# Weight streaming: the staging ring of raw weights is regrouped from four slots of two K-steps to two slots of four, with its loads, semaphores and waits

A Trainium2 kernel in raw Bass, reviewed for correctness before it was run.

## The reference

~~~python
import jax, jax.numpy as jnp
from jax import lax
import numpy as np
D_MODEL = 4096
BATCH = 1
SEQ = 256
DEPTH = 1
CHUNK = 64
WINDOW = 128
WIN_CHUNKS = WINDOW // CHUNK
ATTN_HEAD_DIM = 128
ATTN_Q_HEADS = D_MODEL // 256
ATTN_KV_HEADS = ATTN_Q_HEADS // 4
ATTN_WIDTH = ATTN_Q_HEADS * ATTN_HEAD_DIM
KV_WIDTH = ATTN_KV_HEADS * ATTN_HEAD_DIM
HGRN_HEADS = D_MODEL // 256
HGRN_EXPAND = 128
HGRN_HEAD_V = 128
HGRN_WIDTH = HGRN_HEADS * HGRN_EXPAND
HGRN_V_WIDTH = HGRN_HEADS * HGRN_HEAD_V
SPLITS = (ATTN_WIDTH, KV_WIDTH, KV_WIDTH, ATTN_WIDTH,
          HGRN_WIDTH, HGRN_WIDTH, HGRN_V_WIDTH, HGRN_V_WIDTH,
          D_MODEL, D_MODEL)
N_IN = int(sum(SPLITS))
SPLIT_POINTS = tuple(int(p) for p in np.cumsum(SPLITS)[:-1])
EPS = 1e-6
kernel_name = "hybrid_swa_sink_hgrn2_gated_merge"
def rmsnorm(x, gain):
    xf = x.astype(jnp.float32)
    y = xf * lax.rsqrt(jnp.mean(xf * xf, axis=-1, keepdims=True) + EPS)
    return (y * gain.astype(jnp.float32)).astype(x.dtype)
def _band(t, n_chunks):
    parts = [jnp.pad(t, ((0, 0), (j, 0), (0, 0), (0, 0), (0, 0)))[:, :n_chunks]
             for j in range(WIN_CHUNKS - 1, -1, -1)]
    return jnp.concatenate(parts, axis=2)
def window_sink_attention(q, k, v, sinks):
    B, S, _ = q.shape
    n_chunks = S // CHUNK
    grp = ATTN_Q_HEADS // ATTN_KV_HEADS
    qc = q.reshape(B, n_chunks, CHUNK, ATTN_KV_HEADS, grp, ATTN_HEAD_DIM)
    kb = _band(k.reshape(B, n_chunks, CHUNK, ATTN_KV_HEADS, ATTN_HEAD_DIM), n_chunks)
    vb = _band(v.reshape(B, n_chunks, CHUNK, ATTN_KV_HEADS, ATTN_HEAD_DIM), n_chunks)
    scale = ATTN_HEAD_DIM ** -0.5
    scores = jnp.einsum('bnckgd,bnmkd->bnkgcm', qc, kb).astype(jnp.float32) * scale
    shift = jnp.repeat(jnp.arange(WIN_CHUNKS - 1, -1, -1), CHUNK)
    valid = (jnp.arange(n_chunks)[:, None] - shift[None, :]) >= 0
    scores = jnp.where(valid[None, :, None, None, None, :], scores, -jnp.inf)
    sink = sinks.astype(jnp.float32).reshape(1, 1, ATTN_KV_HEADS, grp, 1, 1)
    m = jnp.maximum(jnp.max(scores, axis=-1, keepdims=True), sink)
    p = jnp.exp(scores - m)
    p = p / (jnp.sum(p, axis=-1, keepdims=True) + jnp.exp(sink - m))
    o = jnp.einsum('bnkgcm,bnmkd->bnckgd', p.astype(v.dtype), vb)
    return o.reshape(B, S, ATTN_WIDTH)
def hgrn2_chunkwise(q, f, i, lb):
    B, S, _ = q.shape
    n_chunks = S // CHUNK
    qf = jax.nn.silu(q.astype(jnp.float32))
    fg = lb + (1.0 - lb) * jax.nn.sigmoid(f.astype(jnp.float32))
    kf = 1.0 - fg
    gf = jnp.log(fg)
    vf = i.astype(jnp.float32)
    def to_chunks(t, d):
        return t.reshape(B, n_chunks, CHUNK, HGRN_HEADS, d).transpose(1, 0, 3, 2, 4)
    causal = jnp.tril(jnp.ones((CHUNK, CHUNK), dtype=bool))
    def step(state, xs):
        qc, kc, gc, vc = xs
        G = jnp.cumsum(gc, axis=2)
        diff = G[:, :, :, None, :] - G[:, :, None, :, :]
        decay = jnp.exp(jnp.where(causal[:, :, None], diff, -jnp.inf))
        attn = jnp.einsum('bhtk,bhsk,bhtsk->bhts', qc, kc, decay)
        o = (jnp.einsum('bhts,bhsv->bhtv', attn, vc)
             + jnp.einsum('bhtk,bhkv->bhtv', qc * jnp.exp(G), state))
        G_last = G[:, :, -1:, :]
        state = (jnp.exp(G_last[:, :, 0, :])[..., None] * state
                 + jnp.einsum('bhsk,bhsv->bhkv', kc * jnp.exp(G_last - G), vc))
        return state, o
    s0 = jnp.zeros((B, HGRN_HEADS, HGRN_EXPAND, HGRN_HEAD_V), jnp.float32)
    _, o = lax.scan(step, s0, (to_chunks(qf, HGRN_EXPAND), to_chunks(kf, HGRN_EXPAND),
                               to_chunks(gf, HGRN_EXPAND), to_chunks(vf, HGRN_HEAD_V)))
    return o.transpose(1, 0, 3, 2, 4).reshape(B, S, HGRN_HEADS, HGRN_HEAD_V)
def setup_inputs(seed: int = 0) -> dict:
    key = jax.random.key(seed)
    ks = jax.random.split(key, 10)
    f32 = jnp.float32
    x = jax.random.normal(ks[0], (BATCH, SEQ, D_MODEL), f32)
    norm_gain = 1.0 + 0.02 * jax.random.normal(ks[1], (DEPTH, D_MODEL), f32)
    w_in = jax.random.normal(ks[2], (DEPTH, D_MODEL, N_IN), f32) * D_MODEL ** -0.5
    attn_sinks = 0.5 * jax.random.normal(ks[3], (DEPTH, ATTN_Q_HEADS), f32)
    lb_logits = jax.random.normal(ks[4], (DEPTH + 1, HGRN_WIDTH), f32)
    hgrn_norm_gain = 1.0 + 0.02 * jax.random.normal(ks[5], (DEPTH, HGRN_V_WIDTH), f32)
    w_up_attn = jax.random.normal(ks[6], (DEPTH, ATTN_WIDTH, D_MODEL), f32) * ATTN_WIDTH ** -0.5
    w_up_hgrn = jax.random.normal(ks[7], (DEPTH, HGRN_V_WIDTH, D_MODEL), f32) * HGRN_V_WIDTH ** -0.5
    w_out = jax.random.normal(ks[8], (DEPTH, D_MODEL, D_MODEL), f32) * D_MODEL ** -0.5
    final_norm_gain = 1.0 + 0.02 * jax.random.normal(ks[9], (D_MODEL,), f32)
    return {"x": x, "norm_gain": norm_gain, "w_in": w_in, "attn_sinks": attn_sinks,
            "lb_logits": lb_logits, "hgrn_norm_gain": hgrn_norm_gain,
            "w_up_attn": w_up_attn, "w_up_hgrn": w_up_hgrn, "w_out": w_out,
            "final_norm_gain": final_norm_gain}
def reference(x, norm_gain, w_in, attn_sinks, lb_logits, hgrn_norm_gain,
              w_up_attn, w_up_hgrn, w_out, final_norm_gain):
    B, S, _ = x.shape
    lower_bounds = jnp.cumsum(jax.nn.softmax(lb_logits.astype(jnp.float32), axis=0), axis=0)
    for l in range(DEPTH):
        h = rmsnorm(x, norm_gain[l])
        proj = jnp.einsum('bsd,dn->bsn', h, w_in[l])
        qa, ka, va, za, qb, fb, ib, zb, ga, gb = jnp.split(proj, SPLIT_POINTS, axis=-1)
        a = window_sink_attention(qa, ka, va, attn_sinks[l]) * jax.nn.silu(za)
        ob = hgrn2_chunkwise(qb, fb, ib, lower_bounds[l])
        ob = ob * lax.rsqrt(jnp.mean(ob * ob, axis=-1, keepdims=True) + EPS)
        ob = ob.reshape(B, S, HGRN_V_WIDTH) * hgrn_norm_gain[l].astype(jnp.float32)
        b = ob.astype(x.dtype) * jax.nn.silu(zb)
        y = (jax.nn.sigmoid(ga) * jnp.einsum('bsc,cd->bsd', a, w_up_attn[l])
             + jax.nn.sigmoid(gb) * jnp.einsum('bsc,cd->bsd', b, w_up_hgrn[l]))
        x = x + jnp.einsum('bsd,de->bse', y, w_out[l])
    return rmsnorm(x, final_norm_gain)
_drawn_inputs = setup_inputs
def setup_inputs(seed=0):
    import zlib
    import numpy as np
    out = dict(_drawn_inputs(seed))
    spreads = {}
    factors = {'norm_gain': 5.871, 'attn_sinks': 8.0, 'hgrn_norm_gain': 8.0, 'final_norm_gain': 2.81}
    for name, (base, spread) in spreads.items():
        noise = np.random.default_rng([zlib.crc32(name.encode()), seed]).standard_normal(out[name].shape)
        drawn = base * np.exp(spread * noise) if base else spread * noise
        out[name] = __import__('jax').numpy.asarray(drawn.astype(out[name].dtype))
    for name, factor in factors.items():
        out[name] = (out[name] * factor).astype(out[name].dtype)
    return out
~~~

## The kernel before

This version passed the check below.

Parts that the change does not touch are left out, as marked.

~~~python
from contextlib import ExitStack
import concourse.bass as bass
from concourse import mybir
P = 128
F32 = mybir.dt.float32
F32R = mybir.dt.float32r
ALU = mybir.AluOpType
ACT = mybir.ActivationFunctionType
AX = mybir.AxisListType
AX_X = AX.X
SEQ = 256
TT = SEQ // P
D = 4096
KT = D // P
HD = 128
HEADS = 16
KVH = 4
GH = 4
GROUPS = HEADS // GH
CHUNK = 64
CHUNKS = SEQ // CHUNK
BLK = GH * HD
WID = HEADS * HD
UT = WID // P
NB = D // BLK
EPS = 1e-6
SCALE = float(HD) ** -0.5
C_QA, C_KA, C_VA, C_ZA = 0, WID, WID + KVH * HD, WID + 2 * KVH * HD
C_QB = C_ZA + WID
C_FB, C_IB, C_ZB = C_QB + WID, C_QB + 2 * WID, C_QB + 3 * WID
C_GA = C_ZB + WID
C_GB = C_GA + D
HALVES = [P // 2 >> i for i in range(7)]
NL = len(HALVES)
INNER = range(1, NL - 1)
L_G = len(INNER)
L_END = L_G + 1
L_X = L_END + 1
SEEN = P + CHUNK
NEAR = P + P // 2
T_LEV = 0
T_DIAG = T_LEV + NL * P // 2
T_AM = T_DIAG + P
T_SCAN = T_AM + P + SEEN
T_ID = T_SCAN + SEQ
T_MEAN = T_ID + P
T_ALL = T_MEAN + P
X_CUTS = [0, 512, 1536, 2560, D]
SQ = 512
SQ_N = D // SQ
SQ_AT = [4 + 3 * i for i in range(SQ_N)]
FINAL = [0, BLK] + [D - BLK - i * 2 * BLK for i in (2, 1, 0)] + [D]
RING = 4
N_HG = GROUPS * 4 * KT
N_KV = N_HG + 2 * KT
N_AT = N_KV + GROUPS * 2 * KT
N_GATE = 2 * KT + 2 * UT
N_MERGE = N_AT + NB * N_GATE
LEVEL_ARGS = [22, 23, 24, 25, 26]
Y_AT = [0, 2] + [GH * (j - 1) for j in range(2, NB)]
def count(base, per=0, it=0):
    def c(k=0, unit=1):
        if isinstance(it, int):
            return (base + per * it + k) // unit
        assert per % unit == 0
        return it * (per // unit) + (base + k) // unit
    return c
def build(nc, x, norm_gain, w_in, attn_sinks, lb_logits, hgrn_norm_gain, w_up_attn, w_up_hgrn,
          w_out, final_norm_gain, tables, out):
    ctx = ExitStack()
    with ctx:
        def sb(name, shape, dt=F32):
            return ctx.enter_context(nc.sbuf_tensor(name, shape, dt))
        def sem(name):
            return ctx.enter_context(nc.semaphore(name))
        raw = sb("raw", [P, RING, 2, BLK])
        w_hi = sb("w_hi", [P, RING, BLK], F32R)
        w_lo = sb("w_lo", [P, RING, BLK], F32R)
        h_hi = sb("h_hi", [P, KT, SEQ], F32R)
        h_lo = sb("h_lo", [P, KT, SEQ], F32R)
        region_base = nc.sbuf_base
        sb("branch_region", [P, 4 * UT * SEQ])
        proj_base = nc.sbuf_base
        sb("proj_region", [P, NB * GH * SEQ])
        k_att = sb("k_att", [P, GH, SEQ])
        v_att = sb("v_att", [P, TT, BLK])
        tab = sb("tab", [P, T_ALL])
        vec = sb("vec", [P, 80])
        lb = sb("lb", [P, HEADS])
        oml = sb("oml", [P, HEADS])
        sink = sb("sink", [P, HEADS])
        ssq = sb("ssq", [P, TT, NB])
        small = sb("small", [P, 16])
        sums = sb("sums", [P, TT, SQ_N])
        eps_t = sb("eps_t", [P, 1])
        def at(base, name, shape, dt=F32):
            n = 4
            for s in shape[1:]:
                n *= s
            return nc.alloc_sbuf_tensor_at(name, shape, dt, offset=base), base + n
# ... lines 101 to 122 left out
        fgain, q = at(q, "fgain", [P, D])
        sq_o, q = at(q, "sq_o", [P, BLK])
        proj, _ = at(proj_base, "proj", [P, NB, GH * SEQ])
        sq_x, q = at(proj_base, "sq_x", [P, SQ])
        sq_v, q = at(q, "sq_v", [P, SQ])
        q = proj_base + 4 * 4 * GH * SEQ
        s_sb, q = at(q, "s_sb", [P, P + SEQ])
        p_t, q = at(q, "p_t", [P, 3, P])
        qw, q = at(q, "qw", [P, SEQ])
        aa, q = at(q, "aa", [P, TT, HD])
        mx, q = at(q, "mx", [P, 8])
        negm, q = at(q, "negm", [P, 8])
        rowsum, q = at(q, "rowsum", [P, 8])
        esink, q = at(q, "esink", [P, 8])
        den, q = at(q, "den", [P, 8])
        rden, q = at(q, "rden", [P, 8])
        turn_a, q = at(q, "turn_a", [P, TT, BLK])
        assert q <= proj_base + 4 * NB * GH * SEQ
        sig_b = k_att[:, :, :].rearrange("p h t -> p (h t)").rearrange("p (t n) -> p t n", t=TT)
        y_row = v_att
        acc = ctx.enter_context(nc.psum_tensor("acc", [P, 2, 2 * BLK], F32))
        lev = ctx.enter_context(nc.psum_tensor("lev", [P, 2 * 512], F32))
        mis = ctx.enter_context(nc.psum_tensor("mis", [P, 512], F32))
        outp = ctx.enter_context(nc.psum_tensor("outp", [P, 512], F32))
        w_landed = [sem(f"w_landed{i}") for i in range(RING)]
        hi_ready = sem("hi_ready")
        lo_ready = sem("lo_ready")
        pe_done = sem("pe_done")
        tile0_done = sem("tile0_done")
        ident_in, tab_in, vec_in, sink_in = sem("ident_in"), sem("tab_in"), sem("vec_in"), sem("sink_in")
        x_landed = [sem(f"x_landed{i}") for i in range(len(X_CUTS) - 1)]
        eps_set = sem("eps_set")
        xsq, xsq_v = sem("xsq"), sem("xsq_v")
        xs_sum, xs_root, xs_rs = sem("xs_sum"), sem("xs_root"), sem("xs_rs")
        x_tr, h_hi_done, h_lo_done = sem("x_tr"), sem("h_hi_done"), sem("h_lo_done")
        vec_tr, vec_ready = sem("vec_tr"), sem("vec_ready")
        lb_chain, lb_exp, lb_ready = sem("lb_chain"), sem("lb_exp"), sem("lb_ready")
        sig_f_done = sem("sig_f_done")
        staged, turned = sem("staged"), sem("turned")
        silu_done, i_copied, kv_copied, qa_copied = sem("silu_done"), sem("i_copied"), sem("kv_copied"), sem("qa_copied")
        fg_done, kf_done, ln_done, g_done = sem("fg_done"), sem("kf_done"), sem("ln_done"), sem("g_done")
        dec_args, dec_done, dec_mul = sem("dec_args"), sem("dec_done"), sem("dec_mul")
        levels_done, cross_done, cross_copied = sem("levels_done"), sem("cross_done"), sem("cross_copied")
        ends_used, masked, att_done = sem("ends_used"), sem("masked"), sem("att_done")
        ho_done, osq_done, root_done, rs_done = sem("ho_done"), sem("osq_done"), sem("root_done"), sem("rs_done")
        bb_done, bb_tr, b_hi_done, b_lo_done = sem("bb_done"), sem("bb_tr"), sem("b_hi_done"), sem("b_lo_done")
        qw_done, score_done, s_masked, mx_done, negm_done = sem("qw_done"), sem("score_done"), sem("s_masked"), sem("mx_done"), sem("negm_done")
        unseen_zero = sem("unseen_zero")
        p_exp, den_done, rden_done = sem("p_exp"), sem("den_done"), sem("rden_done")
# ... lines 172 to 187 left out
        def level_scores(t, i):
            half = P // 2
            if i == 0:
                o = mis[:, t * half:(t + 1) * half]
            elif i in INNER:
                o = lev[:, t * 512 + (i - 1) * half:t * 512 + i * half]
            else:
                o = near_scores(t)[:, P:NEAR]
            return o.rearrange("p (c m) -> p c m", m=HALVES[i])
        def late_half(ap, i):
            return ap.rearrange("p (c two m) -> p c two m", two=2, m=HALVES[i])[:, :, 1, :]
        def near_scores(t):
            return lev[:, (t + 1) * 512 - NEAR:(t + 1) * 512]
        spots = [lev[:, 0:512], lev[:, 512:1024], mis[:, :], outp[:, :]]
        def heads(slot):
            return proj[:, bass.ds(slot, 1), :].rearrange("p one (h t) -> p (one h) t", h=GH)
        def flat(slot):
            return proj[:, bass.ds(slot, 1), :].rearrange("p one n -> p (one n)")
        def rows(slot):
            return proj[:, bass.ds(slot, 1), :].rearrange("p one (t n) -> p (one t) n", t=TT)
        def hinted(engine, end):
            return nc.Fori(1, end, engines=(engine.engine,), hint_back_edge=True)
        def x_piece(col):
            return next(i for i in range(len(X_CUTS) - 1) if X_CUTS[i] <= col < X_CUTS[i + 1])
        block = ctx.enter_context(nc.Block())
        @block.sync
        def _(sp):
            sp.dma_start(vrow[0:32, :], norm_gain.rearrange("a (c p) -> (a c) p", p=P)).then_inc(vec_in, 16)
            sp.dma_start(tab[:, T_ID:], tables[:, T_ID:]).then_inc(ident_in, 16)
            def load_x(i):
                cols = slice(X_CUTS[i], X_CUTS[i + 1])
                sp.dma_start(x_in[:, :, cols], x_rows[:, :, cols]).then_inc(x_landed[i], 16)
            def load_steps(n, w, col, steps, first=0):
                with sp.Fori(0, steps // (2 * RING)) as c:
                    for r in range(RING):
                        sp.wait_ge(lo_ready, c * (2 * RING) + n(2 * r - 2 * RING + 2))
                        sp.dma_start(raw[:, r, :, :], w[:, bass.ds(c * (2 * RING) + (first + 2 * r), 2), bass.ds(col, BLK)]
                                     ).then_inc(w_landed[r], 16)
            def load_first(w, col):
                for r in range(RING):
                    load_x(r)
                    sp.dma_start(raw[:, r, :, :], w[:, 2 * r:2 * r + 2, bass.ds(col, BLK)]).then_inc(w_landed[r], 16)
                sp.dma_start(tab[:, 0:T_ID], tables[:, 0:T_ID]).then_inc(tab_in, 16)
                with sp.Fori(1, KT // (2 * RING)) as c:
                    for r in range(RING):
                        sp.wait_ge(lo_ready, c * (2 * RING) + (2 * r - 2 * RING + 2))
                        sp.dma_start(raw[:, r, :, :], w[:, bass.ds(c * (2 * RING) + 2 * r, 2), bass.ds(col, BLK)]
                                     ).then_inc(w_landed[r], 16)
            load_first(w_in_r, C_FB)
            for b, c0 in ((1, C_QB), (2, C_IB), (3, C_ZB)):
                load_steps(count(b * KT), w_in_r, c0, KT)
            with sp.Fori(1, GROUPS) as g:
                for b, c0 in enumerate((C_FB, C_QB, C_IB, C_ZB)):
                    load_steps(count(b * KT, 4 * KT, g), w_in_r, g * BLK + c0, KT)
            load_steps(count(N_HG), w_in_r, C_KA, KT)
            load_steps(count(N_HG + KT), w_in_r, C_VA, KT)
            with sp.Fori(0, GROUPS) as g:
                for b, c0 in enumerate((C_QA, C_ZA)):
                    load_steps(count(N_KV + b * KT, 2 * KT, g), w_in_r, g * BLK + c0, KT)
            with sp.Fori(0, NB) as j:
                load_steps(count(N_AT, N_GATE, j), w_in_r, j * BLK + C_GA, KT)
                load_steps(count(N_AT + KT, N_GATE, j), w_in_r, j * BLK + C_GB, KT)
                load_steps(count(N_AT + 2 * KT, N_GATE, j), w_ua_r, j * BLK, UT)
                load_steps(count(N_AT + 2 * KT + UT, N_GATE, j), w_uh_r, j * BLK, UT)
            fgain_rows = final_norm_gain.rearrange("(a d) -> a d", a=1).broadcast_to([P, D])
            def load_tail(n, par):
                cols = bass.ds(n * BLK, BLK)
                sp.dma_start(xr[:, :, cols], x_rows[:, :, cols]).then_inc(xr_in[par], 16)
                sp.dma_start(fgain[:, cols], fgain_rows[:, cols]).then_inc(xr_in[par], 16)
            load_steps(count(N_MERGE), w_out_r, 0, KT // 2)
            sp.wait_ge(pe_done, N_MERGE)
            load_tail(0, 0)
            load_steps(count(N_MERGE + KT // 2), w_out_r, 0, KT // 2, first=KT // 2)
            load_tail(1, 1)
            load_steps(count(N_MERGE + KT), w_out_r, BLK, KT)
            with sp.Fori(1, NB // 2) as m:
                for b in range(2):
                    load_tail(m * 2 + b, b)
                    load_steps(count(N_MERGE + b * KT, 2 * KT, m), w_out_r, m * (2 * BLK) + b * BLK, KT)
            for i in range(len(FINAL) - 1):
                cols = slice(FINAL[i], FINAL[i + 1])
                for t, fin in enumerate((fin_0, fin_1)):
                    sp.wait_ge(fin, i + 1)
                    sp.dma_start(out_rows[:, t, cols], xr[:, t, cols]).then_inc(stored, 16)
            sp.wait_ge(stored, (len(FINAL) - 1) * TT * 16)
        @block.tensor
        def _(pe):
            def step_r(n, k, par, l_hi, l_lo, kt, last, free, rows_done=None):
                s = k % RING
                if kt == 0 and free is not None:
                    pe.wait_ge(*free)
                outs = [(acc[:, par, t * BLK:(t + 1) * BLK], slice(t * P, (t + 1) * P)) for t in range(TT)]
                pe.wait_ge(hi_ready, n(k + 1))
                for o, tok in outs:
                    nc.tensor.matmul(o, l_hi[:, kt, tok], w_hi[:, s, :], start=kt == 0, stop=False)
                    nc.tensor.matmul(o, l_lo[:, kt, tok], w_hi[:, s, :], start=False, stop=False)
                pe.wait_ge(lo_ready, n(k + 1))
                for t, (o, tok) in enumerate(outs):
                    m = nc.tensor.matmul(o, l_hi[:, kt, tok], w_lo[:, s, :], start=False, stop=last)
                    if last and t == 0 and rows_done is not None:
                        m.then_inc(rows_done, 1)
# ... lines 289 to 327 left out
            def attn_scores(k, hd, g):
                if k == 13:
                    pe.wait_ge(qw_done, hd(1))
                    keys = k_att[:, bass.ds(g, 1), :].rearrange("p one t -> p (one t)")
                    nc.tensor.matmul(lev[:, 0:P], qw[:, 0:P], keys[:, 0:P], start=True, stop=True)
                    nc.tensor.matmul(lev[:, P:P + SEEN], qw[:, P:SEQ], keys[:, SEQ - SEEN:], start=True, stop=True).then_inc(score_done, 1)
            def attn_side(k, hd, g):
# ... lines 335 to 340 left out
                if k == 8:
                    pe.wait_ge(pt_copied, hd(1))
                    pe.wait_ge(kv_copied, 2)
                    vh = v_att[:, :, bass.ds(g * HD, HD)]
                    nc.tensor.matmul(outp[:, 0:P], p_t[:, 0, :], vh[:, 0, :], start=True, stop=True)
                    nc.tensor.matmul(outp[:, P:SEQ], p_t[:, 1, :], vh[:, 0, :], start=True, stop=False)
# ... lines 347 to 367 left out
            def hgrn_group(n, g, hd, nt, prev_slot, side):
                before = [(i_copied, g), (silu_done, g * 2), (sig_f_done, g + 1), (silu_done, g * 2 + 1)]
                for b in range(4):
                    free = before[b] if side or b >= 2 else None
                    for k in range(KT):
# ... lines 373 to 378 left out
                        if side:
                            hgrn_side(k, lambda i, b=b: hd(b + i), prev_slot, b, g)
                        elif b == 0 and k % 2 == 0 and k // 2 + 3 < KT // 2:
                            input_pair(k // 2 + 3)
            for p in range(3):
                input_pair(p)
            hgrn_group(count(0), 0, None, count(0), 4, False)
            with hinted(pe, GROUPS) as g:
                hgrn_group(count(0, 4 * KT, g), g, count(-GH, GH, g), count(0, 2, g), ((g + 1) % 2) * 4, True)
            last_set = ((GROUPS - 1) % 2) * 4
# ... lines 389 to 400 left out
            def attn_blocks(n, hd, g, nt):
                before = [(qa_copied, g + 1), (silu_done, g + (2 * GROUPS + 1))]
                for b in range(2):
                    for k in range(KT):
# ... lines 405 to 409 left out
                        attn_scores(k % 16, lambda i, u=kk // 16: hd(u + 1 + i), g if kk < 48 else g + 1)
            with hinted(pe, GROUPS) as g:
                attn_blocks(count(N_KV, 2 * KT, g), count(-GH, GH, g), g - 1, count(2 * GROUPS + 1, 1, g))
            def y_turn(j):
# ... lines 414 to 429 left out
                if side:
                    pe.wait_ge(a_lo_done, HEADS)
                    pe.wait_ge(b_lo_done, HEADS)
                for k in range(UT):
                    step_r(n, 2 * KT + k, 0, a_hi, a_lo, k, k == UT - 1, (sig_a_done, j + 1))
                for k in range(UT):
                    step_r(n, 2 * KT + UT + k, 1, b_hi, b_lo, k, k == UT - 1, (sig_b_done, j + 1))
            merge(count(N_AT), 0, True)
            with hinted(pe, NB) as j:
                merge(count(N_AT, N_GATE, j), j, False)
            def project(n, before, first):
                for b in range(2):
                    for k in range(KT):
                        if first and b == 0 and k % GH == 0:
                            pe.wait_ge(y_lo_done, k // GH + 1)
                        step_r(n, b * KT + k, b, h_hi, h_lo, k, k == KT - 1, before[b], tile0_done)
                        if first and b == 0 and k == 8:
                            y_turn(NB - 1)
            project(count(N_MERGE), [(ya_done, NB), (yb_part, NB)], True)
            with hinted(pe, NB // 2) as m:
                project(count(N_MERGE, 2 * KT, m), [(res_done, m * 4 - 2), (res_done, m * 4)], False)
        @block.scalar
        def _(act):
            def round_step(n, k, fresh=False):
                if k % 2 == 0:
                    act.wait_ge(w_landed[(k // 2) % RING], (n(k, 2 * RING) + 1) * 16)
                if not (fresh and k < RING):
                    act.wait_ge(pe_done, n(k - RING + 1))
                nc.scalar.activation(w_hi[:, k % RING, :], raw[:, (k // 2) % RING, k % 2, :], ACT.Copy).then_inc(hi_ready, 1)
            def scaled(rows_sb, par, func):
                for t in range(TT):
                    m = nc.scalar.activation(rows_sb[:, t, :], acc[:, par, t * BLK:(t + 1) * BLK], func, scale=small[:, 8 + t:9 + t])
                return m
            def stage(rows_sb, par, n_end, func):
                act.wait_ge(pe_done, n_end)
                scaled(rows_sb, par, func).then_inc(staged, 1)
            def hgrn_epilogue(b, par, n_end, slot):
                if b == 2:
                    act.wait_ge(pe_done, n_end)
                    scaled(rows(slot + 2), par, ACT.Copy).then_inc(i_copied, 1)
                elif b == 3:
                    act.wait_ge(pe_done, n_end)
                    scaled(rows(slot + 3), par, ACT.Silu).then_inc(silu_done, 1)
                else:
                    stage(turn_h, par, n_end, ACT.Sigmoid if b == 0 else ACT.Silu)
            def hgrn_turned(b, par, n_turned, slot):
                if b < 2:
                    act.wait_ge(turned, n_turned)
                    nc.scalar.activation(flat(slot + b), acc[:, par, :], ACT.Copy).then_inc(sig_f_done if b == 0 else silu_done, 1)
            def hgrn_ahead(k, hd):
                if k == 20:
                    act.wait_ge(fg_done, hd(1))
                    nc.scalar.activation(gl[:, :], fg[:, :], ACT.Ln).then_inc(ln_done, 1)
# ... lines 483 to 486 left out
            def hgrn_side(k, hd, groups, slot, b):
                if k == 13:
                    act.wait_ge(cross_done, hd(1))
                    nc.scalar.activation(cross[:, :], outp[:, SEQ:SEQ + P], ACT.Copy).then_inc(cross_copied, 1)
                if k == 24:
                    act.wait_ge(ho_done, hd(1))
# ... lines 493 to 498 left out
                if k == 31:
                    act.wait_ge(bb_tr, hd(1))
                    nc.scalar.activation(b_hi[:, bass.ds(hd(0), 1), :].rearrange("p one t -> p (one t)"), mis[:, 0:SEQ], ACT.Copy,
                                         scale=vec[:, bass.ds(hd(64), 1)]).then_inc(b_hi_done, 1)
            def attn_side(k, hd):
                if k == 5:
                    act.wait_ge(negm_done, hd(1))
                    cuts = (slice(0, P), slice(P + SEQ - SEEN, P + SEQ))
                    for t in range(TT):
                        nc.scalar.activation(s_sb[:, cuts[t]], s_sb[:, cuts[t]], ACT.Exp, bias=negm[:, t:t + 1],
                                             accum_out=rowsum[:, t:t + 1])
                    nc.scalar.activation(esink[:, 0:TT], negm[:, 0:TT], ACT.Exp, bias=sink[:, bass.ds(hd(0), 1)]).then_inc(p_exp, 1)
                if k == 9:
                    act.wait_ge(p_tr, hd(1))
                    nc.scalar.activation(p_t[:, :, :], mis[:, 0:3 * P].rearrange("p (i t) -> p i t", i=3), ACT.Copy).then_inc(pt_copied, 1)
                if k == 15:
                    act.wait_ge(aa_tr, hd(1))
                    nc.scalar.activation(a_hi[:, bass.ds(hd(0), 1), :].rearrange("p one t -> p (one t)"), lev[:, 512:512 + SEQ], ACT.Copy
                                         ).then_inc(a_hi_done, 1)
            def attn_load(k, g, qslot, b):
                if k == 12:
                    nc.scalar.activation(qw[:, :], heads(qslot)[:, b, :], ACT.Copy, scale=SCALE).then_inc(qw_done, 1)
            act.dma_start(vrow[32:64, :], lb_logits.rearrange("a (c p) -> (a c) p", p=P)).then_inc(vec_in, 16)
            act.dma_start(vrow[64:80, :], hgrn_norm_gain.rearrange("a (c p) -> (a c) p", p=P)).then_inc(vec_in, 16)
# ... lines 523 to 532 left out
            def input_pair(p):
                act.wait_ge(x_tr, p + 1)
                for i in range(2):
                    kt = 2 * p + i
                    m = nc.scalar.activation(h_hi[:, kt, :], spots[p % 4][:, i * SEQ:(i + 1) * SEQ], ACT.Copy, scale=vec[:, kt:kt + 1])
                m.then_inc(h_hi_done, 1)
            input_pair(0)
            round_step(count(0), 0, fresh=True)
            round_step(count(0), 1, fresh=True)
            def hgrn_group(n, hd, g, nt, slot, prev_slot, side, first=False):
                for b in range(4):
                    for k in range(KT):
                        kk = b * KT + k
                        if first and b == 0 and k % 2 == 0 and k // 2 + 1 < KT // 2:
                            input_pair(k // 2 + 1)
                        if first and b == 0:
                            if k + 2 < KT:
                                round_step(n, k + 2, fresh=True)
                            if k in SQ_AT:
                                x_squares(SQ_AT.index(k))
# ... lines 553 to 556 left out
                        else:
                            round_step(n, kk)
                        if first and b == 1 and k == 4:
                            act.wait_ge(sink_in, 16)
                            act.wait_ge(xs_rs, 1)
                            act.wait_ge(lb_chain, 2)
                            nc.scalar.activation(lbw[:, 0:32], lbw[:, 0:32], ACT.Exp).then_inc(lb_exp, 1)
                        if k == 12 and not (first and b == 0):
                            pb = (b - 1) % 4
                            hgrn_epilogue(pb, pb % 2, n(b * KT), slot if b else prev_slot)
                        if k == 21 and not (first and b == 0):
                            hgrn_turned((b - 1) % 4, (b - 1) % 2, nt(b), slot if b else prev_slot)
                        if side:
                            hgrn_side(k, lambda i, b=b: hd(b + i), g, prev_slot, b)
                        if side or b == 3:
                            hgrn_ahead(k, lambda i, b=b: hd(b + 1 + i))
            hgrn_group(count(0), count(-GH, GH, 0), 0, count(0), 0, 4, False, first=True)
            with hinted(act, GROUPS) as g:
                hgrn_group(count(0, 4 * KT, g), count(-GH, GH, g), g, count(0, 2, g), (g % 2) * 4, ((g + 1) % 2) * 4, True)
            last_set = ((GROUPS - 1) % 2) * 4
            n = count(N_HG)
            for b in range(4):
                for k in range(KT):
# ... lines 580 to 582 left out
                    if k == 12:
                        if b == 0:
                            hgrn_epilogue(3, 1, n(0), last_set)
                        elif b == 1:
                            stage(turn_h, 0, n(KT), ACT.Copy)
                        elif b == 2:
                            act.wait_ge(pe_done, n(2 * KT))
                            scaled(v_att, 1, ACT.Copy).then_inc(kv_copied, 1)
                        else:
                            stage(turn_h, 0, n(3 * KT), ACT.Copy)
                    if k == 21:
                        if b == 1:
                            act.wait_ge(turned, 2 * GROUPS + 1)
                            nc.scalar.activation(k_att[:, :, :], acc[:, 0, :].rearrange("p (h t) -> p h t", h=GH), ACT.Copy).then_inc(kv_copied, 1)
                        elif b == 3:
                            act.wait_ge(turned, 2 * GROUPS + 2)
                            nc.scalar.activation(flat(0), acc[:, 0, :], ACT.Copy).then_inc(qa_copied, 1)
                    hgrn_side(k, lambda i, b=b: (GROUPS - 1) * GH + b + i, GROUPS, last_set, b)
                    if b < 3:
                        hgrn_ahead(k, lambda i, b=b: (GROUPS - 1) * GH + b + 1 + i)
                    elif k >= 16:
                        attn_load(k % 16, 0, 0, 0)
            with hinted(act, GROUPS) as g:
                n = count(N_KV, 2 * KT, g)
                nt = count(2 * GROUPS + 1, 1, g)
                hd = count(-GH, GH, g)
                for b in range(2):
                    for k in range(KT):
# ... lines 611 to 617 left out
                        if k == 7 and b == 1:
                            stage(turn_a, 0, n(KT), ACT.Copy)
                        if k == 12 and b == 1:
                            act.wait_ge(turned, nt(1))
                            nc.scalar.activation(flat((g % 2) * 2), acc[:, 0, :], ACT.Copy).then_inc(qa_copied, 1)
                        attn_side(k % 16, lambda i, u=kk // 16: hd(u + i))
                        if kk < 48:
# ... lines 625 to 627 left out
            def y_copy(j):
                act.wait_ge(y_turned, j + 1)
                nc.scalar.activation(flat(j), lev[:, :], ACT.Copy).then_inc(y_back, 1)
            def merge(n, j, side):
                for k in range(N_GATE):
# ... lines 633 to 651 left out
            merge(count(N_AT), 0, True)
            with hinted(act, NB) as j:
                merge(count(N_AT, N_GATE, j), j, False)
            def project(n, first, a):
                for b in range(2):
                    for k in range(KT):
                        if first and b == 0 and k in Y_AT:
                            j = Y_AT.index(k)
                            act.wait_ge(y_back, j + 1)
                            nc.scalar.activation(h_hi[:, j * GH:(j + 1) * GH, :], heads(j), ACT.Copy).then_inc(y_hi_done, 1)
                        round_step(n, b * KT + k)
                        if first and b == 0 and k == 12:
                            y_copy(NB - 1)
                        if k == 6 and not (first and b == 0):
                            squares(a(b - 1))
            def squares(i):
                for t in range(TT):
                    act.wait_ge(res_done, i * 2 + (t + 1))
                    m = nc.scalar.activation(sq_o[:, :], xr[:, t, bass.ds(i * BLK, BLK)], ACT.Square,
                                             accum_out=ssq[:, t, bass.ds(i, 1)])
                    m.then_inc(rsq_done, 1)
                    act.wait_ge(rsq_done, i * 2 + (t + 1))
            project(count(N_MERGE), True, count(0))
            with hinted(act, NB // 2) as m:
                project(count(N_MERGE, 2 * KT, m), False, count(0, 2, m))
            nc.scalar.activation(small[:, 6:7], eps_t[:, :], ACT.Sqrt)
            squares(NB - 1)
            act.wait_ge(fs_sum, 1)
            nc.scalar.activation(small[:, 2:4], small[:, 0:2], ACT.Sqrt, scale=1.0 / D, bias=eps_t[:, :]).then_inc(fs_root, 1)
            act.wait_ge(fs_rs, 1)
            act.wait_ge(gained, NB - 1)
            for i in range(len(FINAL) - 2):
                cols = slice(FINAL[i], FINAL[i + 1])
                nc.scalar.activation(xr[:, 1, cols], xr[:, 1, cols], ACT.Copy, scale=small[:, 5:6]).then_inc(fin_1, 1)
        @block.vector
        def _(dve):
            def rest_step(n, k):
                dve.wait_ge(hi_ready, n(k + 1))
                nc.vector.tensor_tensor(w_lo[:, k % RING, :], raw[:, (k // 2) % RING, k % 2, :],
                                        w_hi[:, k % RING, :].bitcast(F32), ALU.subtract).then_inc(lo_ready, 1)
            def hgrn_ahead(k, hd, f_count, slot, b):
                if k == 18:
                    dve.wait_ge(sig_f_done, f_count)
                    dve.wait_ge(lb_ready, 2)
                    f = heads(slot)[:, b, :]
                    nc.vector.tensor_scalar(fg[:, :], f, oml[:, bass.ds(hd(0), 1)], lb[:, bass.ds(hd(0), 1)], ALU.mult, ALU.add).then_inc(fg_done, 1)
                    dve.wait_ge(fg_done, hd(1))
                    nc.vector.tensor_scalar(kf[:, :], fg[:, :], -1.0, 1.0, ALU.mult, ALU.add).then_inc(kf_done, 1)
                if k == 21:
                    dve.wait_ge(ln_done, hd(1))
                    nc.vector.tensor_tensor_scan(g_view, tab[:, T_SCAN:T_SCAN + SEQ], gl[:, :], 0.0, ALU.mult, ALU.add).then_inc(g_done, 1)
                if k in LEVEL_ARGS:
                    i = LEVEL_ARGS.index(k) + 1
                    if i == 1:
                        dve.wait_ge(g_done, hd(1))
                    m = HALVES[i]
                    gv = g_view.rearrange("p (c two m) -> p c two m", two=2, m=m)
                    dv = decay[:, i - 1, :].rearrange("p (c two m) -> p c two m", two=2, m=m)
                    mid = gv[:, :, 0, m - 1:m].broadcast_to([P, SEQ // (2 * m), m])
                    nc.vector.tensor_tensor(dv[:, :, 0, :], mid, gv[:, :, 0, :], ALU.subtract)
                    last = nc.vector.tensor_tensor(dv[:, :, 1, :], gv[:, :, 1, :], mid, ALU.subtract)
                    if i == 4:
                        last.then_inc(dec_args, 1)
# ... lines 715 to 719 left out
            def hgrn_side(k, hd, z_count, slot, b):
# ... lines 721 to 773 left out
                if k == 31:
                    dve.wait_ge(b_hi_done, hd(1))
                    hi = b_hi[:, bass.ds(hd(0), 1), :].rearrange("p one t -> p (one t)").bitcast(F32)
                    nc.vector.scalar_tensor_tensor(b_lo[:, bass.ds(hd(0), 1), :].rearrange("p one t -> p (one t)"), mis[:, 0:SEQ],
                                                   vec[:, bass.ds(hd(64), 1)], hi, ALU.mult, ALU.subtract).then_inc(b_lo_done, 1)
            def attn_side(k, hd, z_count, zslot, b):
                cuts = (slice(0, P), slice(P + SEQ - SEEN, P + SEQ))
# ... lines 781 to 785 left out
                if k == 3:
# ... lines 787 to 789 left out
                    dve.wait_ge(mx_done, hd(1))
                    nc.vector.tensor_scalar(negm[:, 0:TT], mx[:, 0:TT], sink[:, bass.ds(hd(0), 1)], -1.0, ALU.max, ALU.mult
                                            ).then_inc(negm_done, 1)
                if k == 6:
# ... lines 794 to 805 left out
                if k == 15:
                    dve.wait_ge(a_hi_done, hd(1))
                    hi = a_hi[:, bass.ds(hd(0), 1), :].rearrange("p one t -> p (one t)").bitcast(F32)
                    nc.vector.tensor_tensor(a_lo[:, bass.ds(hd(0), 1), :].rearrange("p one t -> p (one t)"), lev[:, 512:512 + SEQ], hi,
                                            ALU.subtract).then_inc(a_lo_done, 1)
            nc.vector.memset(eps_t[:, :], EPS).then_inc(eps_set, 1)
# ... lines 812 to 849 left out
            def hgrn_group(n, hd, g, slot, prev_slot, side):
                for b in range(4):
                    for k in range(KT):
# ... lines 853 to 876 left out
                        if b == 3:
                            hgrn_ahead(k, lambda i: hd(GH + i), g + 1, slot, 0)
                        elif side:
                            hgrn_ahead(k, lambda i, b=b: hd(b + 1 + i), g, prev_slot, b + 1)
            hgrn_group(count(0), count(-GH, GH, 0), 0, 0, 4, False)
# ... lines 882 to 932 left out
            def apply_gain(i):
# ... lines 934 to 936 left out
                nc.vector.tensor_tensor(xr[:, :, cols], xr[:, :, cols], gv, ALU.mult).then_inc(gained, 1)
            def project(n, first, a):
                for b in range(2):
                    for k in range(KT):
# ... lines 941 to 974 left out
_INS = ["x", "norm_gain", "w_in", "attn_sinks", "lb_logits", "hgrn_norm_gain", "w_up_attn", "w_up_hgrn",
# ... lines 976 to 994 left out
def kernel(**inputs):
# ... lines 996 to 1001 left out
    for name in _INS:
        a = _np.ascontiguousarray(inputs[name])
        arrays[f"in_{name}_dram"] = a
        args.append(nc.dram_tensor(f"in_{name}_dram", a.shape, _mybir.dt.from_np(a.dtype), kind="ExternalInput").ap())
    arrays["tables_dram"] = constant_tables(_np)
    args.append(nc.dram_tensor("tables_dram", (P, T_ALL), _mybir.dt.float32, kind="ExternalInput").ap())
    args.append(nc.dram_tensor("out_0_dram", (1, SEQ, D), _mybir.dt.float32, kind="ExternalOutput").ap())
# ... lines 1009 to 1012 left out
~~~

## The change

The kernel streams every weight matrix through the staging buffer `raw`, and this version doubles the size of each steady-state weight DMA from two K-steps to four (1 MiB instead of 512 KiB) to spread the fixed DMA cost over more bytes. The buffer keeps its size: it becomes two slots of four steps, each with its own `w_landed` semaphore. The very first fill still goes in two-step pieces, interleaved with the pieces of `x`, so that the first matmuls need not wait for a whole slot. The ACT and DVE steps index `raw` by the new grouping, and the landing waits count the one extra DMA that each slot receives at the start.

~~~diff
--- before.py
+++ after.py
@@ -50,8 +50,10 @@
 SQ_N = D // SQ
 SQ_AT = [4 + 3 * i for i in range(SQ_N)]
 FINAL = [0, BLK] + [D - BLK - i * 2 * BLK for i in (2, 1, 0)] + [D]
 RING = 4
+LOAD = 4
+LOADS = 2
 N_HG = GROUPS * 4 * KT
 N_KV = N_HG + 2 * KT
 N_AT = N_KV + GROUPS * 2 * KT
 N_GATE = 2 * KT + 2 * UT
@@ -72,9 +74,9 @@
         def sb(name, shape, dt=F32):
             return ctx.enter_context(nc.sbuf_tensor(name, shape, dt))
         def sem(name):
             return ctx.enter_context(nc.semaphore(name))
-        raw = sb("raw", [P, RING, 2, BLK])
+        raw = sb("raw", [P, LOADS, LOAD, BLK])
         w_hi = sb("w_hi", [P, RING, BLK], F32R)
         w_lo = sb("w_lo", [P, RING, BLK], F32R)
         h_hi = sb("h_hi", [P, KT, SEQ], F32R)
         h_lo = sb("h_lo", [P, KT, SEQ], F32R)
@@ -143,9 +145,9 @@
         acc = ctx.enter_context(nc.psum_tensor("acc", [P, 2, 2 * BLK], F32))
         lev = ctx.enter_context(nc.psum_tensor("lev", [P, 2 * 512], F32))
         mis = ctx.enter_context(nc.psum_tensor("mis", [P, 512], F32))
         outp = ctx.enter_context(nc.psum_tensor("outp", [P, 512], F32))
-        w_landed = [sem(f"w_landed{i}") for i in range(RING)]
+        w_landed = [sem(f"w_landed{i}") for i in range(LOADS)]
         hi_ready = sem("hi_ready")
         lo_ready = sem("lo_ready")
         pe_done = sem("pe_done")
         tile0_done = sem("tile0_done")
@@ -217,22 +219,23 @@
             def load_x(i):
                 cols = slice(X_CUTS[i], X_CUTS[i + 1])
                 sp.dma_start(x_in[:, :, cols], x_rows[:, :, cols]).then_inc(x_landed[i], 16)
             def load_steps(n, w, col, steps, first=0):
-                with sp.Fori(0, steps // (2 * RING)) as c:
-                    for r in range(RING):
-                        sp.wait_ge(lo_ready, c * (2 * RING) + n(2 * r - 2 * RING + 2))
-                        sp.dma_start(raw[:, r, :, :], w[:, bass.ds(c * (2 * RING) + (first + 2 * r), 2), bass.ds(col, BLK)]
+                with sp.Fori(0, steps // (LOADS * LOAD)) as c:
+                    for r in range(LOADS):
+                        sp.wait_ge(lo_ready, c * (LOADS * LOAD) + n((r + 1 - LOADS) * LOAD))
+                        sp.dma_start(raw[:, r, :, :], w[:, bass.ds(c * (LOADS * LOAD) + (first + r * LOAD), LOAD), bass.ds(col, BLK)]
                                      ).then_inc(w_landed[r], 16)
             def load_first(w, col):
-                for r in range(RING):
-                    load_x(r)
-                    sp.dma_start(raw[:, r, :, :], w[:, 2 * r:2 * r + 2, bass.ds(col, BLK)]).then_inc(w_landed[r], 16)
+                for i in range(LOADS * LOAD // 2):
+                    load_x(i)
+                    r, half = i // 2, 2 * (i % 2)
+                    sp.dma_start(raw[:, r, half:half + 2, :], w[:, 2 * i:2 * i + 2, bass.ds(col, BLK)]).then_inc(w_landed[r], 16)
                 sp.dma_start(tab[:, 0:T_ID], tables[:, 0:T_ID]).then_inc(tab_in, 16)
-                with sp.Fori(1, KT // (2 * RING)) as c:
-                    for r in range(RING):
-                        sp.wait_ge(lo_ready, c * (2 * RING) + (2 * r - 2 * RING + 2))
-                        sp.dma_start(raw[:, r, :, :], w[:, bass.ds(c * (2 * RING) + 2 * r, 2), bass.ds(col, BLK)]
+                with sp.Fori(1, KT // (LOADS * LOAD)) as c:
+                    for r in range(LOADS):
+                        sp.wait_ge(lo_ready, c * (LOADS * LOAD) + (r + 1 - LOADS) * LOAD)
+                        sp.dma_start(raw[:, r, :, :], w[:, bass.ds(c * (LOADS * LOAD) + r * LOAD, LOAD), bass.ds(col, BLK)]
                                      ).then_inc(w_landed[r], 16)
             load_first(w_in_r, C_FB)
             for b, c0 in ((1, C_QB), (2, C_IB), (3, C_ZB)):
                 load_steps(count(b * KT), w_in_r, c0, KT)
@@ -450,13 +453,17 @@
                 project(count(N_MERGE, 2 * KT, m), [(res_done, m * 4 - 2), (res_done, m * 4)], False)
         @block.scalar
         def _(act):
             def round_step(n, k, fresh=False):
-                if k % 2 == 0:
-                    act.wait_ge(w_landed[(k // 2) % RING], (n(k, 2 * RING) + 1) * 16)
+                r = (k // LOAD) % LOADS
+                if fresh and k < LOADS * LOAD:
+                    if k % 2 == 0:
+                        act.wait_ge(w_landed[r], (k % LOAD // 2 + 1) * 16)
+                elif k % LOAD == 0:
+                    act.wait_ge(w_landed[r], (n(k, LOADS * LOAD) + 2) * 16)
                 if not (fresh and k < RING):
                     act.wait_ge(pe_done, n(k - RING + 1))
-                nc.scalar.activation(w_hi[:, k % RING, :], raw[:, (k // 2) % RING, k % 2, :], ACT.Copy).then_inc(hi_ready, 1)
+                nc.scalar.activation(w_hi[:, k % RING, :], raw[:, (k // LOAD) % LOADS, k % LOAD, :], ACT.Copy).then_inc(hi_ready, 1)
             def scaled(rows_sb, par, func):
                 for t in range(TT):
                     m = nc.scalar.activation(rows_sb[:, t, :], acc[:, par, t * BLK:(t + 1) * BLK], func, scale=small[:, 8 + t:9 + t])
                 return m
@@ -686,9 +693,9 @@
         @block.vector
         def _(dve):
             def rest_step(n, k):
                 dve.wait_ge(hi_ready, n(k + 1))
-                nc.vector.tensor_tensor(w_lo[:, k % RING, :], raw[:, (k // 2) % RING, k % 2, :],
+                nc.vector.tensor_tensor(w_lo[:, k % RING, :], raw[:, (k // LOAD) % LOADS, k % LOAD, :],
                                         w_hi[:, k % RING, :].bitcast(F32), ALU.subtract).then_inc(lo_ready, 1)
             def hgrn_ahead(k, hd, f_count, slot, b):
                 if k == 18:
                     dve.wait_ge(sig_f_done, f_count)
~~~

## The check

The check is the build for the chip, then a run in the instruction-level simulator with its race detector on. The run must end, and the outputs must be finite and agree with the reference within bounds. The ways it can end:

A. it passes
B. a data race: two accesses to the same memory (SBUF, PSUM or DRAM) that nothing orders, a PSUM bank conflict among them
C. a semaphore race: a wait that different increments can meet, or an increment or clear that is not ordered with a wait and can change what the wait sees
D. deadlock or hang: instructions wait on each other for ever, whether the build finds the cycle, the simulator stops, or the run times out
E. NaN or inf turns up in an output or on the way
F. wrong values: finite, but they differ from the reference by more than the check allows
G. a read of memory that was never written or still holds another tile's data, or an access out of bounds
H. the build refuses the kernel: no space, an operand or instruction that the hardware rules do not allow, or a check of the builder such as low-precision accumulation
I. the chip stops the program with an error

## The review, before the run

**Slot reuse in `raw`.** The load of steps 8c+4r to 8c+4r+3 overwrites steps 8(c-1)+4r to 8(c-1)+4r+3. It therefore needs `lo_ready` at 8c+4r-4. The code waits for `c * (LOADS * LOAD) + n((r + 1 - LOADS) * LOAD)`, which gives 8c-4 for r=0 and 8c for r=1. `rest_step` waits on `hi_ready` before it reads, so `lo_ready` also covers ACT's read of the same step. `load_first` from c=1 waits for 4 and then 8, which is right. Safe.

**Grouping.** Every run of `load_steps` has 32 or 16 steps. The bases (`N_HG`=512, `N_KV`=576, `N_AT`=832, `N_MERGE`=1600) and the strides 128, 64 and 96 are all multiples of 8. `(k // LOAD) % LOADS` therefore agrees with the slot SP filled, and `count`'s assertion `per % unit == 0` holds with unit 8. Safe.

**Landing counts in steady state.** Each slot receives two 16-increments at the start and one for each later load. Load i (i ≥ 1) ends at (i+2)·16, and ACT waits for `(n(k, LOADS * LOAD) + 2) * 16`. For k=8 that is 48. A new load on a slot is issued only after `lo_ready` proves that ACT has passed the previous landing wait. One DMA per semaphore is then in flight. Safe.

**Deadlock.** Step s, a multiple of 4, now needs `lo_ready` ≥ s-4 before its load is issued. ACT's own `pe_done` wait for s-3 already needs PE to have finished step s-4, and so `lo_ready` ≥ s-3. The staging wait is the weaker of the two. Before `sp.wait_ge(pe_done, N_MERGE)` the largest load wait is N_MERGE+8, as it was before. No new cycle.

**Space, shapes, bounds.** `raw` has the same byte count. The first pieces write `half:half+2` with half 0 or 2, and i runs over the four entries of `x_landed`. The arithmetic of the split into high and low parts is unchanged. Safe.

**The first fill.** This place deserves the least trust. Previously each of the four first DMAs had its own semaphore. Now i=0 and i=1 both do `.then_inc(w_landed[r], 16)` on `w_landed[0]`, and i=2 and i=3 both do so on `w_landed[1]`. SP issues all four with no wait between them.

ACT separates the pieces by an intermediate value: `act.wait_ge(w_landed[r], (k % LOAD // 2 + 1) * 16)`. That is 16 for k=0 and 32 for k=2, then 16 for k=4 and 32 for k=6.

The waits for 32 are sound, because only both DMAs together reach 32. The waits for 16 are not. A DMA's 16 is a sum of single increments from up to 16 engines that finish independently. The Trainium skill's "DMA: Bandwidth & Descriptors" page says that two DMAs in flight on one semaphore can fill each other's count, and asks for one semaphore per in-flight slot.

With numbers: 15 engines finish piece 0, one of them also finishes piece 1, and the count is 16. ACT then rounds `raw[:, 0, 0, :]` while one engine's share of the partitions has not landed. Issuing both from SP does not help, because completion is not FIFO per issuing engine. The `x` piece between the two makes early completion unlikely but orders nothing.

No other semaphore closes this. At k=0 and k=1 `round_step` skips `pe_done`. `x_landed` concerns `x_in`, and `input_pair(0)` says nothing of `raw`. The visible code elsewhere avoids the pattern: `x_landed` is a list with one semaphore per piece, `ident_in` and `tab_in` are split, and `stored` is awaited at its full total.

A race detector that treats the DMAs as unordered sees a wait for 16 that either of two increments can meet. It could instead report the unordered read of `raw`, or accept the run if it follows the observed landing order. The simulated values would most likely be right in any case.

Chances: A 0.13, B 0.09, C 0.71, D 0.02, E 0.005, F 0.015, G 0.01, H 0.015, I 0.005.

Forecast: C

## The result

The version failed with a semaphore race.

~~~text
SemaphoreRace: Activation (I-8534) waits for semaphore $100 w_landed0 >= 16, which can be met by SP (I-92) (incremented it to 16) and also by SP (I-94) (incremented it to 32): on hardware the wait may pass after either.
~~~

## The repair

A later version passed the same check. Against the failing version:

~~~diff
--- before.py
+++ after.py
@@ -141,18 +141,19 @@
         turn_a, q = at(q, "turn_a", [P, TT, BLK])
         assert q <= proj_base + 4 * NB * GH * SEQ
         sig_b = k_att[:, :, :].rearrange("p h t -> p (h t)").rearrange("p (t n) -> p t n", t=TT)
         y_row = v_att
         acc = ctx.enter_context(nc.psum_tensor("acc", [P, 2, 2 * BLK], F32))
         lev = ctx.enter_context(nc.psum_tensor("lev", [P, 2 * 512], F32))
         mis = ctx.enter_context(nc.psum_tensor("mis", [P, 512], F32))
         outp = ctx.enter_context(nc.psum_tensor("outp", [P, 512], F32))
         w_landed = [sem(f"w_landed{i}") for i in range(LOADS)]
+        w_first = [sem(f"w_first{i}") for i in range(LOADS)]
         hi_ready = sem("hi_ready")
         lo_ready = sem("lo_ready")
         pe_done = sem("pe_done")
         tile0_done = sem("tile0_done")
         ident_in, tab_in, vec_in, sink_in = sem("ident_in"), sem("tab_in"), sem("vec_in"), sem("sink_in")
         x_landed = [sem(f"x_landed{i}") for i in range(len(X_CUTS) - 1)]
         eps_set = sem("eps_set")
         xsq, xsq_v = sem("xsq"), sem("xsq_v")
         xs_sum, xs_root, xs_rs = sem("xs_sum"), sem("xs_root"), sem("xs_rs")
@@ -223,19 +224,20 @@
                 with sp.Fori(0, steps // (LOADS * LOAD)) as c:
                     for r in range(LOADS):
                         sp.wait_ge(lo_ready, c * (LOADS * LOAD) + n((r + 1 - LOADS) * LOAD))
                         sp.dma_start(raw[:, r, :, :], w[:, bass.ds(c * (LOADS * LOAD) + (first + r * LOAD), LOAD), bass.ds(col, BLK)]
                                      ).then_inc(w_landed[r], 16)
             def load_first(w, col):
                 for i in range(LOADS * LOAD // 2):
                     load_x(i)
                     r, half = i // 2, 2 * (i % 2)
-                    sp.dma_start(raw[:, r, half:half + 2, :], w[:, 2 * i:2 * i + 2, bass.ds(col, BLK)]).then_inc(w_landed[r], 16)
+                    sp.dma_start(raw[:, r, half:half + 2, :], w[:, 2 * i:2 * i + 2, bass.ds(col, BLK)]
+                                 ).then_inc(w_landed[r] if half else w_first[r], 16)
                 sp.dma_start(tab[:, 0:T_ID], tables[:, 0:T_ID]).then_inc(tab_in, 16)
                 with sp.Fori(1, KT // (LOADS * LOAD)) as c:
                     for r in range(LOADS):
                         sp.wait_ge(lo_ready, c * (LOADS * LOAD) + (r + 1 - LOADS) * LOAD)
                         sp.dma_start(raw[:, r, :, :], w[:, bass.ds(c * (LOADS * LOAD) + r * LOAD, LOAD), bass.ds(col, BLK)]
                                      ).then_inc(w_landed[r], 16)
             load_first(w_in_r, C_FB)
             for b, c0 in ((1, C_QB), (2, C_IB), (3, C_ZB)):
                 load_steps(count(b * KT), w_in_r, c0, KT)
@@ -451,21 +453,21 @@
             project(count(N_MERGE), [(ya_done, NB), (yb_part, NB)], True)
             with hinted(pe, NB // 2) as m:
                 project(count(N_MERGE, 2 * KT, m), [(res_done, m * 4 - 2), (res_done, m * 4)], False)
         @block.scalar
         def _(act):
             def round_step(n, k, fresh=False):
                 r = (k // LOAD) % LOADS
                 if fresh and k < LOADS * LOAD:
                     if k % 2 == 0:
-                        act.wait_ge(w_landed[r], (k % LOAD // 2 + 1) * 16)
+                        act.wait_ge(w_landed[r] if k % LOAD else w_first[r], 16)
                 elif k % LOAD == 0:
-                    act.wait_ge(w_landed[r], (n(k, LOADS * LOAD) + 2) * 16)
+                    act.wait_ge(w_landed[r], (n(k, LOADS * LOAD) + 1) * 16)
                 if not (fresh and k < RING):
                     act.wait_ge(pe_done, n(k - RING + 1))
                 nc.scalar.activation(w_hi[:, k % RING, :], raw[:, (k // LOAD) % LOADS, k % LOAD, :], ACT.Copy).then_inc(hi_ready, 1)
             def scaled(rows_sb, par, func):
                 for t in range(TT):
                     m = nc.scalar.activation(rows_sb[:, t, :], acc[:, par, t * BLK:(t + 1) * BLK], func, scale=small[:, 8 + t:9 + t])
                 return m
             def stage(rows_sb, par, n_end, func):
                 act.wait_ge(pe_done, n_end)
~~~

## Which parts matter

Each of these was run through the same check:

- only the part of the repair at lines 150 to 150 (from `hi_ready = sem("hi_ready")`) of the failing version: failed with a semaphore race, as before
- the repair without its part at lines 232 to 232 (from `sp.dma_start(raw[:, r, half:half + 2, :], w[:, 2 * i:2 * i + 2, bass.d`) of the failing version: deadlocked ("DeadlockException: Deadlock detected! / simulate(): machine quiescent with 37 timeline(s) still parked — deadlock: /   core 0 I-11912: parked on SemWait { wait: SyncWait { sync_type: semaphore, id: 104, ant_name: Some("hi_ready"), wait_mode: sem_ge_imm, wait_value: Some(1), wait_reg: None }, receive_overhead_ns: 7 }")
- the repair without its part at lines 460 to 462 (from `act.wait_ge(w_landed[r], (k % LOAD // 2 + 1) * 16)`) of the failing version: deadlocked ("DeadlockException: Deadlock detected! / simulate(): machine quiescent with 33 timeline(s) still parked — deadlock: /   core 0 I-11919: parked on SemWait { wait: SyncWait { sync_type: semaphore, id: 104, ant_name: Some("hi_ready"), wait_mode: sem_ge_imm, wait_value: Some(3), wait_reg: None }, receive_overhead_ns: 7 }")

## Why

**The fault.** In `load_first` the first four weight pieces share two semaphores: `.then_inc(w_landed[r], 16)` with `r, half = i // 2, 2 * (i % 2)`. Pieces i=0 and i=1 both raise `w_landed[0]`, and pieces i=2 and i=3 both raise `w_landed[1]`. SP issues all four with no wait between them, so both pieces of a slot can be in flight at once.

`round_step` then tells the two pieces apart by an intermediate count: `act.wait_ge(w_landed[r], (k % LOAD // 2 + 1) * 16)`. For k=0 this asks for 16 on `w_landed[0]`, before ACT reads the half that piece 0 fills. Sixteen means only that one piece's worth of increments has arrived. It can be piece 0, piece 1, or a mixture.

**The message.** It names a wait for `w_landed0 >= 16`. The smallest steady-state wait on that semaphore is (8/8+2)·16 = 48 and k=2 asks for 32, so the waiter is k=0. The incrementers are given as "incremented it to 16" and "incremented it to 32". The first two increments of `w_landed[0]` in SP's code are pieces i=0 and i=1, so I-92 and I-94 are those two. The wait for 32 at k=2 is sound, since only both pieces together reach it before the next load of that slot, which is held back by `lo_ready`.

**The repair.** It adds `w_first`, sends pieces i=0 and i=2 to it with `.then_inc(w_landed[r] if half else w_first[r], 16)`, and waits on `w_landed[r] if k % LOAD else w_first[r]` for 16. Each of the four pieces now has its own semaphore while in flight. The next increment of `w_landed[0]` comes from the load at c=1, which SP issues only after `lo_ready` reaches 4. By then ACT has passed its wait at k=2. This is a cure: the wait now proves that the bytes it guards have landed.

The steady wait goes from `+ 2` to `+ 1` because each `w_landed` now gets one initial DMA instead of two. That line is bookkeeping, not the fault.

**What the part runs show.** Declaring `w_first` alone changes nothing: the semaphore race stays. The increments and the waits must move together.
- Without the SP part, nothing increments `w_first`. ACT stops before its first rounding, which agrees with the reported engine parked on `hi_ready` at 1.
- Without the ACT part, the old waits meet the new increments. In ACT's order, k=0 passes on piece 1's 16, step 1 follows, and k=2 then asks for `w_landed[0]` at 32. In SP's order, the next increment of that semaphore is the c=1 load, placed after a wait for `lo_ready` at 4. ACT at k=2 waits for that load, and SP waits for steps 2 and 3, which ACT has not rounded. Two roundings are done, which agrees with the parked wait on `hi_ready` at 3.

**Not involved.** The new shape of `raw`, the `LOAD` and `LOADS` indexing in ACT and DVE, and SP's load waits on `lo_ready` are untouched by the repair, and the repaired version passed.

**Not settled.** The tool reported one wait only. The wait at k=4 on `w_landed[1]` has the same form and the repair changes it too, but no run shows it reported. Nothing shows whether the failing version's values would have been wrong in the simulator.

## On a chip

It could do harm on a chip: the Trainium skill's page "DMA: Bandwidth & Descriptors" says that DMAs sharing a semaphore can fill each other's count, and records stale partitions seen on trn2 for that reason. Here ACT could round part of the first weight steps before they land and give wrong values in the first projection. How often is not shown, and the piece of `x` issued between the two weight pieces may make it rare.

## The review in hindsight

The forecast was right, and the fault was the place named as deserving the least trust. The deciding step was to write out the waits as numbers ("16 for k=0 and 32 for k=2") beside the list of DMAs on each semaphore. It then separated the sound full total from the unsound partial count: "The waits for 32 are sound, because only both DMAs together reach 32. The waits for 16 are not."

It also looked for another order that might close the gap (`pe_done`, `x_landed`, the shared issuing engine) and found none. It kept the steady-state `+ 2` counts apart from the first fill and cleared them, which the repair bears out: only the constant changes there.

The review left open whether the checker would report the wait itself or the unordered read of `raw`, or accept the observed landing order. The tool reported the wait. No flaw in the argument affected the result.

## What to carry to other kernels

When a change merges several loads into one buffer slot, check whether they also come to share a semaphore. If two DMAs on one semaphore can be in flight together, a wait below their full sum does not say which of them landed; check also that no later DMA can add to that semaphore before a wait for the full sum has passed.
